# A change to a kernel

A Trainium2 kernel in raw Bass. Each change is traced through the code before it is run; then its result is given, and at the end why.

## The inputs

From the reference program:

~~~python
D_MODEL = 2048
BATCH = 1
SEQ = 256
DEPTH = 1
CONF_WIDTH = D_MODEL // 2
CONF_KERNEL = 31
SCONV_WIDTH = D_MODEL // 2
SCONV_KERNEL = 3
HEAD_DIM = 64
N_Q_HEADS = (D_MODEL // 2) // HEAD_DIM
N_KV_HEADS = 4
Q_WIDTH = N_Q_HEADS * HEAD_DIM
KV_WIDTH = N_KV_HEADS * HEAD_DIM
WINDOW = 128
BLOCK = 128
N_BRANCH = 3
D_FF = 4 * D_MODEL
RMS_EPS = 1e-6
LN_EPS = 1e-5
IN_SPLITS = (CONF_WIDTH, CONF_WIDTH,
             SCONV_WIDTH, SCONV_WIDTH, SCONV_WIDTH,
             Q_WIDTH, KV_WIDTH, KV_WIDTH,
             N_BRANCH * D_MODEL)
IN_WIDTH = sum(IN_SPLITS)
kernel_name = "hybrid_conformer_shortconv_swa_sink_block"
_drawn_inputs = setup_inputs
def setup_inputs(seed: int = 0) -> dict:
    key = jax.random.key(seed)
    ks = jax.random.split(key, 20)
    f32 = jnp.float32
    def nrm(k, shape, scale):
        return jax.random.normal(k, shape, f32) * scale
    return {
        "x": nrm(ks[0], (BATCH, SEQ, D_MODEL), 1.0),
        "norm_mix_g": 1.0 + nrm(ks[1], (DEPTH, D_MODEL), 0.02),
        "w_in": nrm(ks[2], (DEPTH, D_MODEL, IN_WIDTH), D_MODEL ** -0.5),
        "gate_b": nrm(ks[3], (DEPTH, N_BRANCH, D_MODEL), 0.02),
        "conf_dw": nrm(ks[4], (DEPTH, CONF_KERNEL, CONF_WIDTH), CONF_KERNEL ** -0.5),
        "conf_ln_g": 1.0 + nrm(ks[5], (DEPTH, CONF_WIDTH), 0.02),
        "conf_ln_b": nrm(ks[6], (DEPTH, CONF_WIDTH), 0.02),
        "w_conf_out": nrm(ks[7], (DEPTH, CONF_WIDTH, D_MODEL), CONF_WIDTH ** -0.5),
        "sconv_w": nrm(ks[8], (DEPTH, SCONV_KERNEL, SCONV_WIDTH), SCONV_KERNEL ** -0.5),
        "w_sconv_out": nrm(ks[9], (DEPTH, SCONV_WIDTH, D_MODEL), SCONV_WIDTH ** -0.5),
        "sinks": nrm(ks[10], (DEPTH, N_Q_HEADS), 0.5),
        "w_attn_out": nrm(ks[11], (DEPTH, Q_WIDTH, D_MODEL), Q_WIDTH ** -0.5),
        "w_mix_out": nrm(ks[12], (DEPTH, D_MODEL, D_MODEL), D_MODEL ** -0.5),
        "norm_ffn_g": 1.0 + nrm(ks[13], (DEPTH, D_MODEL), 0.02),
        "w_up": nrm(ks[14], (DEPTH, D_MODEL, D_FF), D_MODEL ** -0.5),
        "w_down": nrm(ks[15], (DEPTH, D_FF, D_MODEL), D_FF ** -0.5),
        "final_g": 1.0 + nrm(ks[16], (D_MODEL,), 0.02),
    }
def setup_inputs(seed=0):
    import zlib
    import numpy as np
    out = dict(_drawn_inputs(seed))
    spreads = {}
    factors = {'norm_mix_g': 2.852,
     'gate_b': 8.0,
     'conf_ln_g': 60.392,
     'conf_ln_b': 64.0,
     'sinks': 64.0,
     'norm_ffn_g': 11.644,
     'final_g': 8.469}
    for name, (base, spread) in spreads.items():
        noise = np.random.default_rng([zlib.crc32(name.encode()), seed]).standard_normal(out[name].shape)
        drawn = base * np.exp(spread * noise) if base else spread * noise
        out[name] = __import__('jax').numpy.asarray(drawn.astype(out[name].dtype))
    for name, factor in factors.items():
        out[name] = (out[name] * factor).astype(out[name].dtype)
    return out
~~~

## The kernel

This version passes the check below. Parts that the changes do not touch are left out, as marked.

~~~python
import concourse.bass as bass
from concourse import mybir
from contextlib import ExitStack
F32 = mybir.dt.float32
F32R = mybir.dt.float32r
ACT = mybir.ActivationFunctionType
ALU = mybir.AluOpType
AX = mybir.AxisListType
P = 128
D = 2048
SEQ = 256
FF = 4 * D
NT = D // P
W2 = D // 2
HT = W2 // P
TAPS = 31
TAPS3 = 3
HD = 64
HEADS = W2 // HD
KVH = 4
KVW = KVH * HD
BLK = 128
SC = 3 * BLK
MASKED = -3.0e38
RMS_EPS = 1e-6
LN_EPS = 1e-5
COLS = 256
KT = 4
ROWS = KT * P
RING = 4
LOOKAHEAD = 3
KFULL = D // ROWS
KHALF = W2 // ROWS
DCOLS = 512
DKT = KT * COLS // DCOLS
DROWS = DKT * P
KDOWN = D // DROWS
NBLK = D // DCOLS
# ... lines 39 to 42 left out
PR_GB, PR_G2, PR_G1 = 0, 48, 80
PR_LNG, PR_LNB, PR_W3, PR_DW = 128, 136, 144, 256
PR_A, PR_B = 64, 40
class Phase:
    def __init__(self, name, trips, groups, slab0, group0):
        self.name, self.trips, self.slab0, self.group0 = name, trips, slab0, group0
        self.slabs = []
        for n, size in enumerate(groups):
            self.slabs += [(n, i, size) for i in range(size)]
        self.ngroups = len(groups)
        self.nslabs = len(self.slabs)
        assert self.nslabs % RING == 0
def plan():
# ... lines 56 to 62 stand in the diff
        s, g = s + trips * ph.nslabs, g + trips * ph.ngroups
    for name, trips, groups in (("up", 4, [KFULL] * 2), ("down", NBLK // 2, [KDOWN] * 2)):
        ph = phases[name] = Phase(name, trips, groups, s, g)
        s, g = s + trips * ph.nslabs, g + trips * ph.ngroups
    return phases
PH = plan()
CHUNKS = FF // D
CHUNK_SLABS = sum(PH[name].trips * PH[name].nslabs for name in ("up", "down"))
CHUNK_GROUPS = sum(PH[name].trips * PH[name].ngroups for name in ("up", "down"))
TOTAL = PH["up"].slab0 + CHUNKS * CHUNK_SLABS
CONV_SHORT = dict(enumerate([2, 2, 2, 1, 2, 2, 2, 0, 1, 1, 1, 0]))
CONV_B = dict(enumerate([1, 1, 2, 1, 0, 2, 2, 1, 1, 1, 2, 1]))
AT = {"scores": (2, 4), "top": (2, 4), "exp": ((3, 3), (6, 6)), "norm": (4, 7), "transpose": (6, 9),
# ... lines 76 to 81 stand in the diff
            body(PH[name], c, t)
    body(PH["glu"], 0, 0)
    loop("glu", first=1)
    loop("short")
    body(PH["kv"], 0, 0)
    for t in range(PH["q"].trips):
        body(PH["q"], 0, t)
    body("v tokens", 0, 0)
    loop("B")
# ... lines 91 to 97 stand in the diff
    loop("down", first=1)
    with eng.Fori(1, CHUNKS - 1) as c:
        loop("up", c)
        loop("down", c)
    loop("up", CHUNKS - 1)
    for t in range(PH["down"].trips):
        body(PH["down"], CHUNKS - 1, t)
# ... lines 105 to 110 left out
def build(nc, x, norm_mix_g, w_in, gate_b, conf_dw, conf_ln_g, conf_ln_b, w_conf_out, sconv_w,
          w_sconv_out, sinks, w_attn_out, w_mix_out, norm_ffn_g, w_up, w_down, final_g, out):
    w_in, w_conf_out, w_sconv_out = w_in[0], w_conf_out[0], w_sconv_out[0]
    w_attn_out, w_mix_out, w_up, w_down = w_attn_out[0], w_mix_out[0], w_up[0], w_down[0]
    ctx = ExitStack()
    with ctx:
        def sb(name, shape, dt=F32):
            return ctx.enter_context(nc.sbuf_tensor(name, shape, dt))
        def sem(name):
            return ctx.enter_context(nc.semaphore(name))
# ... lines 121 to 127 stand in the diff
        PADL = TAPS - 1
        GLU_AT = HT * 2 * SEQ
        CONV_AT = GLU_AT + HT * (PADL + SEQ)
        REGION = CONV_AT + HT * SEQ
        region = sb("region", [P, REGION])
        def view(name, whole, offset, shape, dt=F32):
            return nc.alloc_sbuf_tensor_at(name, shape, dt, offset=nc.lookup_mloc(whole).addr + 4 * offset)
        z_c = view("z_c", region, 0, [P, HT, 2, SEQ], F32R)
# ... lines 136 to 148 stand in the diff
        k_dup = sb("k_dup", [P, KVH, SEQ])
        v_tok = sb("v_tok", [P, 2, KVW])
        pair = [sb(f"pair{i}", [P, 2, SEQ]) for i in range(3)]
        second = sb("second", [P, 2, SEQ])
        gate = sb("gate", [P, 2, SEQ])
        gated = sb("gated", [P, 2, (TAPS3 - 1) + SEQ])
        probs = sb("probs", [P, 2, 2, SC])
        probs_t = sb("probs_t", [P, 2, SC])
        q_now = sb("q_now", [P, 2, SEQ])
# ... lines 158 to 160 left out
        ident = sb("ident", [P, P])
        ones = sb("ones", [P, P])
        rstd = sb("rstd", [P, SEQ])
        stat = sb("stat", [P, SEQ])
        par = sb("par", [P, 512])
        sinkb = sb("sinkb", [P, HEADS])
        top = sb("top", [P, 2, 2, 2])
        neg_top = sb("neg_top", [P, 2, 2, 2])
        sink_d = sb("sink_d", [P, 2, 2, 2])
        sink_e = sb("sink_e", [P, 2, 2, 2])
# ... lines 171 to 177 stand in the diff
        hi_done, lo_done, slab_used = sem("hi_done"), sem("lo_done"), sem("slab_used")
        half_copied, half_sum, evac_done = sem("half_copied"), sem("half_sum"), sem("evac_done")
        zeroed, consts, par_t, par_ok = sem("zeroed"), sem("consts"), sem("par_t"), sem("par_ok")
        warm, rows_g_in, rows_in = sem("warm"), sem("rows_g_in"), sem("rows_in")
        x_in = [sem(f"x_in{i}") for i in range(4)]
        x_t, x_copied, x_hi, x_hi2, h_lo, x_sq = (sem(n) for n in ("x_t", "x_copied", "x_hi", "x_hi2", "h_lo", "x_sq"))
        fold1, stat1, var1, root1, rstd1 = sem("fold1"), sem("stat1"), sem("var1"), sem("root1"), sem("rstd1")
        glu_sig, glu_done, gated_done, short_step, z_b_f, z_b_hi, z_b_lo = (sem(n) for n in (
            "glu_sig", "glu_done", "gated_done", "short_step", "z_b_f", "z_b_hi", "z_b_lo"))
        conv_a, conv_b, conv_c = sem("conv_a"), sem("conv_b"), sem("conv_c")
        k_in, v_t, v_copied = sem("k_in"), sem("v_t"), sem("v_copied")
        q_ready, v_ready, s_ready, masked, top_step, exp_done, norm_step, t_ready, t_copied, o_ready, o_step = (
            sem(n) for n in ("q_ready", "v_ready", "s_ready", "masked", "top_step", "exp_done", "norm_step",
# ... lines 191 to 200 stand in the diff
        def both(t2):
# ... lines 202 to 214 stand in the diff
                if ph.name in ("B", "C", "A"):
                    b = {"A": 0, "B": 1, "C": 2}[ph.name]
                    col = t * (2 * COLS) + (n // 2) * COLS
                    if n % 2:
                        w = (w_conf_out, w_sconv_out, w_attn_out)[b]
                    else:
                        w, col = w_in, col + (C_G + b * D)
                    row = i * ROWS
# ... lines 223 to 241 stand in the diff
                    sp.dma_start(w_raw[:, k % RING], w[bass.ds(row, ROWS), bass.ds(col, COLS)]
                                 .rearrange("(a p) n -> p a n", p=P)).then_inc(raw_full[k % RING], 16)
            def trip(ph, c, t):
                if ph == "v tokens":
                    return
                for k in range(ph.nslabs):
                    if ph.name == "glu" and isinstance(t, int) and t == 0 and k == 1:
# ... lines 249 to 252 left out
                    if ph.name == "q" and k == 2 and t == 0:
                        sp.wait_ge(evac_done, PH["kv"].group0 + 1)
                        for half in range(2):
                            for odd in range(2):
                                sp.dma_start(k_dup[half * HD:(half + 1) * HD, odd:KVH:2, :],
                                             pair[0][odd * HD:(odd + 1) * HD, :, :]).then_inc(k_in, 16)
                    load_slab(ph, c, t, k)
                    if ph.name == "up" and isinstance(c, int) and c == 0 and isinstance(t, int) and t == 0 and k == 4:
                        sp.wait_ge(evac_done, PH["mix"].group0)
# ... lines 262 to 276 left out
            for i in range(4):
                b, cols = i % 2, slice((i // 2) * W2, (i // 2 + 1) * W2)
# ... lines 279 to 282 left out
        def _(pool):
# ... lines 284 to 295 left out
            def square(i):
# ... lines 297 to 299 left out
            def add(i):
# ... lines 301 to 314 left out
        def _(act):
# ... lines 316 to 325 left out
            def start_pair(i):
# ... lines 327 to 330 left out
                act.activation(h_hl[:, 2 * i, 0, :], res[:, 2 * i, :], ACT.Copy,
                               scale=par[:, PR_G1 + 2 * i:PR_G1 + 2 * i + 1]).then_inc(x_hi, 1)
# ... lines 333 to 349 left out
            def exps(t, p, e):
                act.wait_ge(top_step, t * 10 + 5 * p + 5)
                for b, cols in ((0, slice(0, BLK)), (1, slice(BLK, SC))):
                    act.activation(probs[:, p, e, cols], probs[:, p, e, cols], ACT.Exp,
                                   bias=neg_top[:, p, e, b:b + 1],
                                   accum_out=denom[:, p, e, b:b + 1]).then_inc(exp_done, 1)
                if e == 1:
                    act.activation(sink_e[:, p], sink_d[:, p], ACT.Exp).then_inc(exp_done, 1)
            def copy_t(t, p):
# ... lines 359 to 361 left out
                for e in range(2):
                    act.activation(probs_t[:, e, :], aux[2 + e][:, 0:SC], ACT.Copy).then_inc(t_copied, 1)
            def ln_square(i):
                act.wait_ge(ln_v, 6 + i)
                act.activation(glu[:, 4 * i:4 * i + 4, 0:SEQ], conv[:, 4 * i:4 * i + 4, :], ACT.Square).then_inc(ln_act, 1)
            def ln_root():
                act.wait_ge(ln_v, 12)
                act.activation(stat[:, :], stat[:, :], ACT.Sqrt).then_inc(ln_act, 1)
            def ln_sigmoid(part):
                for j in range(4 * part, 4 * part + 4):
                    act.wait_ge(ln_v, 14 + j)
                    act.activation(glu[:, j, 0:SEQ], conv[:, j, :], ACT.Sigmoid,
                                   bias=par[:, PR_LNB + j:PR_LNB + j + 1]).then_inc(ln_act, 1)
            def ln_hi(i):
                act.wait_ge(ln_v, 25 + 4 * i)
# ... lines 377 to 382 stand in the diff
                for k in range(ph.nslabs):
                    hi(ph, c, t, k)
                    n, i, size = ph.slabs[k]
                    ends = i == size - 1
                    g = group_of(ph, c, t, n)
                    if ph.name == "B":
                        if k == 0:
                            act.wait_ge(evac_done, PH["q"].group0 + 4)
                            act.activation(q_now[:, :, :], q_t[:, bass.ds(t * 2, 2), :], ACT.Copy,
                                           scale=float(HD) ** -0.5).then_inc(q_ready, 1)
                            act.wait_ge(k_in, 64)
                            act.activation(k_now[:, :, :], k_dup[:, bass.ds(t, 1), :], ACT.Copy).then_inc(q_ready, 1)
# ... lines 395 to 400 left out
                    if ends and ph.name not in ("mix", "down"):
# ... lines 402 to 405 left out
                        act.activation(second[:, :, :], acc[:, b:b + 2, SEQ:], ACT.Copy).then_inc(half_copied, 1)
                    if ph.name == "glu":
                        if isinstance(t, int) and t == 0 and k == 5:
                            act.wait_ge(var1, 1)
                            act.activation(rstd[:, :], stat[:, :], ACT.Sqrt).then_inc(root1, 1)
                        if ends and n == 1:
                            act.wait_ge(evac_done, g + 1)
                            act.activation(gate[:, :, :], pair[1][:, :, :], ACT.Sigmoid).then_inc(glu_sig, 1)
                    if ph.name == "short" and ends and n == 2:
                        act.wait_ge(z_b_f, t + 1)
                        act.activation(z_ba[:, bass.ds(t * 2, 2), 0, :], pair[2][:, :, :], ACT.Copy).then_inc(z_b_hi, 1)
                    if ph.name in ("B", "C", "A") and n % 2 and i == 0:
                        gates(ph, t, n - 1, {"A": 0, "B": 1, "C": 2}[ph.name])
                    if ph.name == "C" and t * ph.nslabs + k in LN:
                        step, *part = LN[t * ph.nslabs + k]
                        step(*part)
                    if ph.name == "A" and ends and n % 2 == 1:
                        j = t * 2 + n // 2
# ... lines 424 to 444 stand in the diff
                            act.activation(m_hl[:, bass.ds(j * 2, 2), 0, :], pair[n][:, :, :], ACT.Copy).then_inc(hid_hi, 1)
                    if ph.name == "down" and isinstance(c, int) and c == CHUNKS - 1 and ends:
                        j = 2 * t + n
                        act.wait_ge(half_sum, g + 1)
                        act.wait_ge(evac_done, g + 1)
                        for b in range(2):
# ... lines 451 to 457 stand in the diff
            act.wait_ge(rstd3, 1)
            act.wait_ge(y_gain, 8)
            for i in range(2):
                act.activation(yg_tok[:, 1, i * W2:(i + 1) * W2], yg_tok[:, 1, i * W2:(i + 1) * W2], ACT.Copy,
                               scale=tok_stat[:, 2, 1:2]).then_inc(scaled[1], 1)
        @block.vector
        def _(dve):
            def lo(ph, c, t, k):
# ... lines 466 to 470 left out
                dve.tensor_tensor(w_lo[:, q], w_raw[:, q], w_hi[:, q].bitcast(F32), ALU.subtract).then_inc(lo_done, 1)
            def prologue(s):
                dve.wait_ge(hi_done, s + 1)
                dve.tensor_tensor(w_lo[:, s], w_raw[:, s], w_hi[:, s].bitcast(F32), ALU.subtract).then_inc(lo_done, 1)
# ... lines 475 to 498 left out
            def mean_eps(dst, src, scale, eps, done):
                dve.tensor_scalar(dst, src, scale, eps, ALU.mult, ALU.add).then_inc(done, 1)
            def tap(tile, k, step, at):
                w = par[:, bass.ds(tile * TAPS + (PR_DW + k), 1)]
                src = glu[:, bass.ds(tile, 1), k:k + SEQ]
                dst = conv[:, bass.ds(tile, 1), :]
# ... lines 505 to 582 left out
            def ln_silu(part):
                for j in range(4 * part, 4 * part + 4):
                    dve.wait_ge(ln_act, 4 + j)
                    dve.scalar_tensor_tensor(conv[:, j, :], conv[:, j, :], par[:, PR_LNB + j:PR_LNB + j + 1],
                                             glu[:, j, 0:SEQ], ALU.add, ALU.mult).then_inc(ln_v, 1)
            def ln_lo(part):
                dve.wait_ge(ln_act, 12 + part)
                tiles = slice(4 * part, 4 * part + 4)
                dve.tensor_tensor(z_ba[:, tiles, 1, :], conv[:, tiles, :],
                                  z_ba[:, tiles, 0, :].bitcast(F32), ALU.subtract).then_inc(ln_v, 1)
# ... lines 593 to 599 left out
                    tap(tile, k, conv_c, done_c[0] - 1)
                    done_c[0] += 1
            def taps_b(t, k, part):
                if CONV_B[k] > part:
                    m = TAPS_SHORT + part + sum(CONV_B[m] for m in range(k))
# ... lines 605 to 610 stand in the diff
                    dve.tensor_copy(v_tok[:, :, :].rearrange("p b n -> p (b n)"), aux[2][:, :]).then_inc(v_copied, 1)
                    return
                for k in range(ph.nslabs):
                    if ph.name == "B":
                        for p in range(2):
                            if k == AT["norm"][p]:
                                normalise(t, p)
                        if k == 0:
                            dve.wait_ge(v_copied, 1)
                            dve.wait_ge(consts, 5)
                            for half in range(2):
                                dve.tensor_copy(v_now[:, :, half * HD:(half + 1) * HD],
                                                v_tok[:, :, bass.ds(t * HD, HD)]).then_inc(v_ready, 1)
# ... lines 624 to 627 left out
                    if ph.name == "glu" and isinstance(t, int) and t == 0:
                        if k == 3:
                            dve.wait_ge(stat1, 1)
                            mean_eps(stat[:, :], aux[2][:, 0:SEQ], 1.0 / D, RMS_EPS, var1)
                            dve.wait_ge(root1, 1)
                            dve.reciprocal(rstd[:, :], rstd[:, :]).then_inc(rstd1, 1)
# ... lines 634 to 649 stand in the diff
                            dve.wait_ge(glu_done, 4)
                            dve.wait_ge(par_ok, 6)
                        first = sum(CONV_SHORT[m] for m in range(k))
                        for m in range(first, first + CONV_SHORT[k]):
                            tap(t, m, conv_a, t * TAPS_SHORT + m)
                        if k in (8, 9, 10):
                            m = k - 8
                            for e in range(2):
                                src = gated[:, e, m:m + SEQ]
                                w = par[:, bass.ds(t * 2 + (PR_W3 + m * HT + e), 1)]
                                if m == 0:
                                    dve.wait_ge(gated_done, t + 1)
                                    dve.tensor_scalar(pair[1][:, e, :], src, w, None, ALU.mult).then_inc(short_step, 1)
                                else:
                                    dve.wait_ge(short_step, t * 6 + (2 * (m - 1) + e + 1))
                                    dve.scalar_tensor_tensor(pair[1][:, e, :], src, w, pair[1][:, e, :], ALU.mult,
                                                             ALU.add).then_inc(short_step, 1)
# ... lines 667 to 677 left out
                    if ph.name == "C":
# ... lines 679 to 681 left out
                        if at in LN:
                            step, *part = LN[at]
                            step(*part)
                    if not ends:
                        continue
                    dve.wait_ge(slab_used, s + 1)
                    halves = [acc[:, bank(ph, n):bank(ph, n) + 2, i * SEQ:(i + 1) * SEQ] for i in range(2)]
                    def total(dst, scale):
                        dve.wait_ge(half_copied, copies(ph, c, t, n))
# ... lines 691 to 700 stand in the diff
                            dve.wait_ge(glu_sig, t + 1)
                            dve.tensor_tensor(glu[:, bass.ds(t * 2, 2), PADL:PADL + SEQ], pair[0][:, :, :],
                                              gate[:, :, :], ALU.mult).then_inc(glu_done, 1)
                    elif ph.name == "short":
                        total(pair[n][:, :, :], both(rstd))
                        dve.wait_ge(evac_done, g + 1)
                        if n == 1:
                            dve.tensor_tensor(gated[:, :, TAPS3 - 1:], pair[0][:, :, :], pair[1][:, :, :],
                                              ALU.mult).then_inc(gated_done, 1)
                        if n == 2:
                            dve.wait_ge(short_step, t * 6 + 6)
                            dve.tensor_tensor(pair[2][:, :, :], pair[2][:, :, :], pair[1][:, :, :], ALU.mult).then_inc(z_b_f, 1)
                            dve.wait_ge(z_b_hi, t + 1)
                            dve.tensor_tensor(z_ba[:, bass.ds(t * 2, 2), 1, :], pair[2][:, :, :],
                                              z_ba[:, bass.ds(t * 2, 2), 0, :].bitcast(F32), ALU.subtract).then_inc(z_b_lo, 1)
# ... lines 716 to 720 left out
                    elif ph.name in ("B", "C", "A"):
                        j = t * 2 + n // 2
                        first = {"B": 0, "C": 16, "A": 32}[ph.name]
                        dve.wait_ge(gate_sig, j * 2 + (first + 2))
# ... lines 725 to 729 left out
                        else:
                            total(pair[1][:, :, :], gate[:, :, :])
                            dve.wait_ge(evac_done, g + 1)
                            dve.tensor_tensor(m, m, pair[1][:, :, :], ALU.add).then_inc(m_sum, 1)
                        if ph.name == "A":
# ... lines 735 to 753 stand in the diff
                        dve.wait_ge(evac_done, g + 1)
                        dve.scalar_tensor_tensor(pair[n][:, :, :], pair[n][:, :, :], 0.0, pair[n][:, :, :], ALU.max,
                                                 ALU.mult).then_inc(hid_f, 1)
                        dve.wait_ge(hid_hi, c * 8 + j + 1)
                        dve.tensor_tensor(m_hl[:, bass.ds(j * 2, 2), 1, :], pair[n][:, :, :],
                                          m_hl[:, bass.ds(j * 2, 2), 0, :].bitcast(F32), ALU.subtract).then_inc(hid_lo, 1)
# ... lines 760 to 781 stand in the diff
            dve.reciprocal(tok_stat[:, 2, :], tok_stat[:, 1, :]).then_inc(rstd3, 1)
            dve.wait_ge(rstd3, 1)
            dve.wait_ge(y_gain, 2 * NBLK)
            for i in range(2):
                dve.tensor_scalar(yg_tok[:, 0, i * W2:(i + 1) * W2], yg_tok[:, 0, i * W2:(i + 1) * W2],
                                  tok_stat[:, 2, 0:1], None, ALU.mult).then_inc(scaled[0], 1)
        @block.tensor
        def _(pe):
            def products(ph, c, t, k, act_hl):
                n, i, size = ph.slabs[k]
                s, g, q = slab_of(ph, c, t, k), group_of(ph, c, t, n), k % RING
                pe.wait_ge(lo_done, s + 1)
                if i == 0 and not (isinstance(g, int) and g < 2):
                    pe.wait_ge(evac_done, g - 1)
                b = bank(ph, n)
# ... lines 797 to 814 stand in the diff
                if i == 0:
                    pe.wait_ge(evac_done, g - 1)
                b = bank(ph, n)
                hi, lo = wide_rows(w_hi[:, q]), wide_rows(w_lo[:, q])
                for a in range(DKT):
                    kt = i * DKT + a
                    first, final = kt == 0, kt == size * DKT - 1
                    for m in range(2):
                        h_h, h_l = (m_hl[:, kt, h, m * P:(m + 1) * P] for h in range(2))
                        pe.matmul(acc[:, b + m, :], h_h, hi[:, a, :], start=first, stop=False)
                        pe.matmul(acc[:, b + m, :], h_h, lo[:, a, :], start=False, stop=False)
                        last = pe.matmul(acc[:, b + m, :], h_l, hi[:, a, :], start=False, stop=final)
                last.then_inc(slab_used, 1)
            def transposed(dst, src):
                return pe.transpose(dst, src, ident[0:src.shape[0], 0:src.shape[0]])
            def sum_over_partitions(src_done, value, done):
                pe.wait_ge(src_done, value)
                pe.matmul(aux[2][:, 0:SEQ], ones[:, :], stat[:, :] if src_done is not fold1 else merged[:, 0, :],
                          start=True, stop=True).then_inc(done, 1)
            pe.wait_ge(consts, 2)
            pe.wait_ge(rows_g_in, 16)
            transposed(aux[3][:, PR_G1:PR_G1 + NT], rows_g[:, :]).then_inc(par_t, 1)
            def transpose_x(i):
                if i % 2 == 0:
                    pe.wait_ge(x_in[i // 2], 16)
                if i >= 3:
                    pe.wait_ge(x_copied, i - 2)
# ... lines 842 to 848 stand in the diff
            def parameters():
                pe.wait_ge(rows_in, 7 * 16)
                transposed(aux[3][:, 0:PR_A], rows_a[:, :])
                transposed(aux[3][:, PR_LNG:PR_LNG + PR_B], rows_b[:, :])
                for j in range(HT):
                    at = PR_DW + j * TAPS
                    last = transposed(aux[3][:, at:at + TAPS], dw_rows[:, j * P:(j + 1) * P])
                last.then_inc(par_t, 1)
            def scores(t, p):
# ... lines 858 to 862 left out
                for b, cols in ((0, slice(0, BLK)), (1, slice(BLK, SC))):
                    for e in range(2):
                        part = slice(e * HD, (e + 1) * HD)
                        last = pe.matmul(aux[e][:, cols], q_now[part, p, b * BLK:(b + 1) * BLK],
# ... lines 867 to 869 left out
            def transposes(t, p):
                pe.wait_ge(norm_step, t * 12 + 6 * p + 6)
                for e in range(2):
                    for b in range(3):
                        cols = slice(b * BLK, (b + 1) * BLK)
                        last = transposed(aux[2 + e][:, cols], probs[:, p, e, cols])
                last.then_inc(t_ready, 1)
            def values(t, p):
# ... lines 878 to 880 left out
                for e in range(2):
# ... lines 882 to 884 left out
                    last = pe.matmul(aux[p][:, at + BLK:at + SEQ], v_now[:, 1, :], probs_t[:, e, 2 * BLK:], start=False, stop=True)
                last.then_inc(o_ready, 1)
            OPERAND = {"B": z_ba, "C": z_c, "A": z_ba}
            def trip(ph, c, t):
                if ph == "v tokens":
                    pe.wait_ge(evac_done, PH["kv"].group0 + 2)
                    for b in range(2):
                        for e in range(2):
                            last = transposed(aux[2][:, b * KVW + e * P:b * KVW + (e + 1) * P],
# ... lines 894 to 896 left out
                for k in range(ph.nslabs):
                    n, i, size = ph.slabs[k]
                    operand = h_hl
# ... lines 900 to 916 left out
                    if ph.name in ("B", "C", "A") and n % 2:
                        operand = OPERAND[ph.name]
                        if ph.name == "B":
                            pe.wait_ge(z_b_lo, 4)
                        elif ph.name == "C":
                            pe.wait_ge(o_step, 32)
                        else:
                            pe.wait_ge(ln_v, 31)
                    if ph.name == "C" and t * ph.nslabs + k == 28:
                        sum_over_partitions(ln_v, 4, ln_pe)
# ... lines 927 to 953 stand in the diff
def kernel(**inputs):
    import numpy as np
    import concourse.bacc as bacc
    from concourse.bass_utils import run_bass_kernel_spmd
# ... lines 958 to 967 left out
~~~

## The check

Each version is built for the chip and then run in the instruction-level simulator with its race detector on. The run must end, and the outputs must be finite and agree with the reference within bounds. A version can fail by a data race, a semaphore race, a deadlock, NaN or inf, wrong values, a read of memory that it has not written, or a refusal by the build. The simulator fills memory that was never written with NaN and refuses most reads of bytes that still belong to an earlier tile.

## Change 1, to the kernel above

~~~diff
--- before.py
+++ after.py
@@ -56,7 +56,7 @@
     rows = [("glu", 4, [KFULL] * 2), ("short", 4, [KFULL] * 3), ("kv", 1, [KFULL] * 2),
             ("q", 2, [KFULL] * 2),
             ("B", 4, [KFULL, KHALF] * 2), ("C", 4, [KFULL, KHALF] * 2), ("A", 4, [KFULL, KHALF] * 2),
-            ("mix", 4, [KFULL] * 2)]
+            ("mix", NBLK // 2, [KDOWN] * 2)]
     phases, s, g = {}, 0, 0
     for name, trips, groups in rows:
         ph = phases[name] = Phase(name, trips, groups, s, g)
@@ -76,6 +76,7 @@
       "copy": (6, 9), "values": (8, 11), "out": 10}
 TAPS_SHORT, TAPS_B = sum(CONV_SHORT.values()), sum(CONV_B.values())
 assert TAPS_SHORT + TAPS_B == TAPS
+MIX_T = 2
 def walk(eng, body):
     def loop(name, c=0, first=0):
         with eng.Fori(first, PH[name].trips) as t:
@@ -91,7 +92,8 @@
     for t in range(PH["C"].trips):
         body(PH["C"], 0, t)
     loop("A")
-    loop("mix")
+    for t in range(PH["mix"].trips):
+        body(PH["mix"], 0, t)
     body(PH["up"], 0, 0)
     loop("up", first=1)
     body(PH["down"], 0, 0)
@@ -121,7 +123,7 @@
         w_raw = sb("w_raw", [P, RING, KT, COLS])
         w_hi = sb("w_hi", [P, RING, KT, COLS], F32R)
         w_lo = sb("w_lo", [P, RING, KT, COLS], F32R)
-        res = sb("res", [P, NT, SEQ])
+        y_tok = sb("y_tok", [P, 2, D])
         h_hl = sb("h_hl", [P, NT, 2, SEQ], F32R)
         z_ba = sb("z_ba", [P, HT, 2, SEQ], F32R)
         merged = sb("merged", [P, NT, SEQ])
@@ -136,13 +138,12 @@
         glu = view("glu", region, GLU_AT, [P, HT, PADL + SEQ])
         conv = view("conv", region, CONV_AT, [P, HT, SEQ])
         m_hl = view("m_hl", region, 0, [P, NT, 2, SEQ], F32R)
-        x_tok = view("x_tok", region, 0, [P, 2, D])
+        res = view("res", region, 0, [P, NT, SEQ])
         dw_rows = view("dw_rows", region, GLU_AT, [TAPS, W2])
         rows_g = view("rows_g", region, CONV_AT, [NT, P])
         rows_a = view("rows_a", region, CONV_AT + P, [PR_A, P])
         rows_b = view("rows_b", region, CONV_AT + 2 * P, [PR_B, P])
-        y_tok = view("y_tok", merged, 0, [P, 2, D])
-        yg_tok = view("yg_tok", res, 0, [P, 2, D])
+        yg_tok = view("yg_tok", merged, 0, [P, 2, D])
         gf_row = view("gf_row", z_ba, 0, [P, D])
         square = view("square", z_ba, D, [P, DCOLS])
         q_t = sb("q_t", [P, HT, SEQ])
@@ -171,7 +172,8 @@
         denom = sb("denom", [P, 2, 2, 2])
         rdenom = sb("rdenom", [P, 2, 2, 2])
         tok_stat = sb("tok_stat", [P, 4, 2])
-        part_sq = sb("part_sq", [P, 2, NBLK])
+        part_sq = sb("part_sq", [P, 2, 2, NBLK])
+        mix_stat = sb("mix_stat", [P, 4, 2])
         acc = ctx.enter_context(nc.psum_tensor("acc", [P, 8, 512], F32))
         aux = [acc[:, 4 + i, :] for i in range(4)]
         raw_full = [sem(f"raw_full{i}") for i in range(RING)]
@@ -191,10 +193,11 @@
                              "t_ready", "t_copied", "o_ready", "o_step"))
         ln_v, ln_pe, ln_act = sem("ln_v"), sem("ln_pe"), sem("ln_act")
         gate_sig, m_sum, m_hi, m_lo = sem("gate_sig"), sem("m_sum"), sem("m_hi"), sem("m_lo")
-        r_hi, r_sq, r_lo, r_sum = sem("r_hi"), sem("r_sq"), sem("r_lo"), sem("r_sum")
-        fold2, stat2, var2, root2, rstd2 = sem("fold2"), sem("stat2"), sem("var2"), sem("root2"), sem("rstd2")
+        r_t, r_hi, r_sq, r_lo = sem("r_t"), sem("r_hi"), sem("r_sq"), sem("r_lo")
+        sum2, var2, root2, inv2, diag2, stat2, rstd2 = (sem(n) for n in (
+            "sum2", "var2", "root2", "inv2", "diag2", "stat2", "rstd2"))
         hid_f, hid_hi, hid_lo = sem("hid_f"), sem("hid_hi"), sem("hid_lo")
-        gf_in, y_t, y_copied, y_sq, y_gain = sem("gf_in"), sem("y_t"), sem("y_copied"), sem("y_sq"), sem("y_gain")
+        gf_in, y_sq, y_gain = sem("gf_in"), sem("y_sq"), sem("y_gain")
         sum3, var3, root3, rstd3, stored = (sem(n) for n in ("sum3", "var3", "root3", "rstd3", "stored"))
         scaled = [sem("scaled0"), sem("scaled1")]
         block = ctx.enter_context(nc.Block())
@@ -202,13 +205,15 @@
             return t2[:, None, :].to_broadcast((P, 2, SEQ))
         def wide_rows(slab):
             return slab.rearrange("p (k b) n -> p k (b n)", k=DKT)
+        def mix_t(tile):
+            return aux[tile // 2 % 4][:, tile % 2 * SEQ:(tile % 2 + 1) * SEQ]
         def bank(ph, n):
             return 2 * n if ph.ngroups == 3 else 2 * (n % 2)
         @block.sync
         def _(sp):
             def load_x(i):
                 cols = slice(i * D // 4, (i + 1) * D // 4)
-                sp.dma_start(x_tok[:, :, cols], x[0][:, cols].rearrange("(b p) n -> p b n", p=P)).then_inc(x_in[i], 16)
+                sp.dma_start(y_tok[:, :, cols], x[0][:, cols].rearrange("(b p) n -> p b n", p=P)).then_inc(x_in[i], 16)
             def load_slab(ph, c, t, k):
                 n, i, _ = ph.slabs[k]
                 s = slab_of(ph, c, t, k)
@@ -223,19 +228,19 @@
                 else:
                     w, starts = {"glu": (w_in, (C_AVAL, C_AGATE)), "short": (w_in, (C_C, C_BH, C_B)),
                                  "kv": (w_in, (C_K, C_V)), "q": (w_in, (C_Q, C_Q + COLS)),
-                                 "mix": (w_mix_out, (0, COLS)), "up": (w_up, (0, COLS)),
+                                 "mix": (w_mix_out, (0, DCOLS)), "up": (w_up, (0, COLS)),
                                  "down": (w_down, (0, DCOLS))}[ph.name]
-                    step = DCOLS * 2 if ph.name == "down" else COLS * (1 if ph.name in ("glu", "short") else 2)
+                    step = DCOLS * 2 if ph.name in ("mix", "down") else COLS * (1 if ph.name in ("glu", "short") else 2)
                     col = t * step + starts[n]
-                    row = i * ROWS
+                    row = i * (DROWS if ph.name in ("mix", "down") else ROWS)
                     if ph.name == "up":
                         col = c * D + col
                     if ph.name == "down":
-                        row = c * D + i * DROWS
+                        row = c * D + row
                 shared = ph.name in ("B", "A")
                 if not (isinstance(s, int) and s < RING or shared and k == 4):
                     sp.wait_ge(lo_done, s + (shared and k == 3) - (RING - 1))
-                if ph.name == "down":
+                if ph.name in ("mix", "down"):
                     sp.dma_start(wide_rows(w_raw[:, k % RING]), w[bass.ds(row, DROWS), bass.ds(col, DCOLS)]
                                  .rearrange("(a p) n -> p a n", p=P)).then_inc(raw_full[k % RING], 16)
                 else:
@@ -377,6 +382,13 @@
                 act.activation(z_ba[:, 4 * i:4 * i + 4, 0, :], conv[:, 4 * i:4 * i + 4, :], ACT.Copy).then_inc(ln_act, 1)
             LN = {30: (ln_square, 0), 31: (ln_square, 1), 36: (ln_root,), 39: (ln_sigmoid, 0), 41: (ln_sigmoid, 1),
                   43: (ln_hi, 0), 44: (ln_hi, 1)}
+            def mix_hi(j):
+                for m in range(4):
+                    tile = 4 * j + m
+                    if m % 2 == 0:
+                        act.wait_ge(r_t, 2 * j + m // 2 + 1)
+                    act.activation(h_hl[:, tile, 0, :], mix_t(tile), ACT.Copy,
+                                   scale=par[:, PR_G2 + tile:PR_G2 + tile + 1]).then_inc(r_hi, 1)
             def trip(ph, c, t):
                 if ph == "v tokens":
                     return
@@ -424,21 +436,22 @@
                         act.wait_ge(m_sum, j + 9)
                         act.activation(m_hl[:, bass.ds(j * 2, 2), 0, :], merged[:, bass.ds(j * 2, 2), :],
                                        ACT.Copy).then_inc(m_hi, 1)
+                    if ph.name == "mix" and i == MIX_T and t * 2 + n > 0:
+                        mix_hi(t * 2 + n - 1)
                     if ph.name == "mix" and ends:
                         j = t * 2 + n
+                        act.wait_ge(half_sum, g + 1)
                         act.wait_ge(evac_done, g + 1)
-                        for e in range(2):
-                            act.activation(h_hl[:, bass.ds(j * 2 + e, 1), 0, :], res[:, bass.ds(j * 2 + e, 1), :], ACT.Copy,
-                                           scale=par[:, bass.ds(j * 2 + (PR_G2 + e), 1)]).then_inc(r_hi, 1)
-                        act.activation(pair[n][:, :, :], res[:, bass.ds(j * 2, 2), :], ACT.Square).then_inc(r_sq, 1)
+                        for b in range(2):
+                            if j or b:
+                                act.wait_ge(r_sq, 2 * j + b)
+                            act.activation(square[:, :], y_tok[:, b, j * DCOLS:(j + 1) * DCOLS], ACT.Square,
+                                           accum_out=part_sq[:, 0, b, j:j + 1]).then_inc(r_sq, 1)
                     if ph.name == "up":
-                        if isinstance(c, int) and c == 0 and isinstance(t, int) and t == 0:
-                            act.wait_ge(y_t, k + 1)
-                            act.activation(y_tok[:, :, 2 * k * P:(2 * k + 2) * P],
-                                           aux[k % 2][:, :].rearrange("p (b n) -> p b n", b=2), ACT.Copy).then_inc(y_copied, 1)
-                        if isinstance(t, int) and t == 0 and k == 2:
+                        if isinstance(c, int) and c == 0 and isinstance(t, int) and t == 0 and k == 1:
+                            mix_hi(NBLK - 1)
                             act.wait_ge(var2, 1)
-                            act.activation(rstd[:, :], stat[:, :], ACT.Sqrt).then_inc(root2, 1)
+                            act.activation(mix_stat[:, 2, :], mix_stat[:, 1, :], ACT.Sqrt).then_inc(root2, 1)
                         if ends:
                             j = t * 2 + n
                             act.wait_ge(hid_f, c * 8 + j + 1)
@@ -451,7 +464,7 @@
                             if j or b:
                                 act.wait_ge(y_sq, 2 * j + b)
                             act.activation(square[:, :], y_tok[:, b, j * DCOLS:(j + 1) * DCOLS], ACT.Square,
-                                           accum_out=part_sq[:, b, j:j + 1]).then_inc(y_sq, 1)
+                                           accum_out=part_sq[:, 1, b, j:j + 1]).then_inc(y_sq, 1)
             walk(act, trip)
             act.wait_ge(var3, 1)
             act.activation(tok_stat[:, 1, :], tok_stat[:, 0, :], ACT.Sqrt).then_inc(root3, 1)
@@ -605,6 +618,12 @@
                     if m == TAPS_SHORT:
                         dve.wait_ge(conv_a, 4 * TAPS_SHORT)
                     tap(t, m, conv_b, None if m == TAPS_SHORT else t * TAPS_B + (m - TAPS_SHORT))
+            def mix_lo(j):
+                for m in range(4):
+                    tile = 4 * j + m
+                    dve.wait_ge(r_hi, tile + 2 - m % 2)
+                    dve.scalar_tensor_tensor(h_hl[:, tile, 1, :], mix_t(tile), par[:, PR_G2 + tile:PR_G2 + tile + 1],
+                                             h_hl[:, tile, 0, :].bitcast(F32), ALU.mult, ALU.subtract).then_inc(r_lo, 1)
             def trip(ph, c, t):
                 if ph == "v tokens":
                     dve.wait_ge(v_t, 1)
@@ -634,16 +653,25 @@
                             dve.wait_ge(rstd1, 1)
                         if k == 5:
                             parameters()
-                    if ph.name == "up" and isinstance(t, int) and t == 0:
+                    if ph.name == "mix" and i == MIX_T and t * 2 + n > 0:
+                        mix_lo(t * 2 + n - 1)
+                    if ph.name == "up" and isinstance(c, int) and c == 0 and isinstance(t, int) and t == 0:
                         if k == 0:
-                            dve.wait_ge(r_sum, 9)
-                            dve.tensor_tensor(stat[:, :], pair[2][:, 0, :], pair[2][:, 1, :], ALU.add).then_inc(fold2, 1)
+                            dve.wait_ge(r_sq, 2 * NBLK)
+                            dve.reduce_sum(mix_stat[:, 0, :], part_sq[:, 0, :, :], AX.X).then_inc(sum2, 1)
+                            dve.wait_ge(sum2, 1)
+                            mean_eps(mix_stat[:, 1, :], mix_stat[:, 0, :], 1.0 / D, RMS_EPS, var2)
                         if k == 1:
+                            mix_lo(NBLK - 1)
+                            dve.wait_ge(root2, 1)
+                            dve.reciprocal(mix_stat[:, 3, :], mix_stat[:, 2, :]).then_inc(inv2, 1)
+                            dve.wait_ge(inv2, 1)
+                            for b in range(2):
+                                dve.tensor_scalar(stat[:, b * P:(b + 1) * P], ident[:, :], mix_stat[:, 3, b:b + 1], None,
+                                                  ALU.mult).then_inc(diag2, 1)
+                        if k == 3:
                             dve.wait_ge(stat2, 1)
-                            mean_eps(stat[:, :], aux[2][:, 0:SEQ], 1.0 / D, RMS_EPS, var2)
-                        if k == 2:
-                            dve.wait_ge(root2, 1)
-                            dve.reciprocal(rstd[:, :], rstd[:, :]).then_inc(rstd2, 1)
+                            dve.tensor_copy(rstd[:, :], aux[0][:, 0:SEQ]).then_inc(rstd2, 1)
                             dve.wait_ge(rstd2, 1)
                     if ph.name == "short":
                         if k == 0:
@@ -691,10 +719,6 @@
                         dve.tensor_tensor(dst, halves[0], second[:, :, :], ALU.add).then_inc(half_sum, 1)
                         dve.wait_ge(half_sum, g + 1)
                         dve.tensor_tensor(dst, dst, scale, ALU.mult).then_inc(evac_done, 1)
-                    def add_total(dst):
-                        dve.tensor_tensor(dst, halves[0], dst, ALU.add).then_inc(half_sum, 1)
-                        dve.wait_ge(half_sum, g + 1)
-                        dve.tensor_tensor(dst, halves[1], dst, ALU.add).then_inc(evac_done, 1)
                     if ph.name in ("glu", "kv"):
                         total(pair[n][:, :, :], both(rstd))
                         if ph.name == "glu" and n == 1:
@@ -735,19 +759,6 @@
                             dve.wait_ge(m_hi, j + 1)
                             dve.tensor_tensor(m_hl[:, bass.ds(j * 2, 2), 1, :], m,
                                               m_hl[:, bass.ds(j * 2, 2), 0, :].bitcast(F32), ALU.subtract).then_inc(m_lo, 1)
-                    elif ph.name == "mix":
-                        j = t * 2 + n
-                        r = res[:, bass.ds(j * 2, 2), :]
-                        add_total(r)
-                        for e in range(2):
-                            dve.wait_ge(r_hi, j * 2 + (e + 1))
-                            dve.scalar_tensor_tensor(h_hl[:, bass.ds(j * 2 + e, 1), 1, :], res[:, bass.ds(j * 2 + e, 1), :],
-                                                     par[:, bass.ds(j * 2 + (PR_G2 + e), 1)],
-                                                     h_hl[:, bass.ds(j * 2 + e, 1), 0, :].bitcast(F32),
-                                                     ALU.mult, ALU.subtract).then_inc(r_lo, 1)
-                        dve.wait_ge(r_sq, j + 1)
-                        dve.wait_ge(r_sum, j + 1)
-                        dve.tensor_tensor(pair[2][:, :, :], pair[2][:, :, :], pair[n][:, :, :], ALU.add).then_inc(r_sum, 1)
                     elif ph.name == "up":
                         j = t * 2 + n
                         total(pair[n][:, :, :], both(rstd))
@@ -760,22 +771,18 @@
                     else:
                         j = t * 2 + n
                         cols = bass.ds(j * DCOLS, DCOLS)
-                        if isinstance(c, int) and c == 0 and isinstance(t, int) and t == 0 and n == 0:
-                            dve.wait_ge(y_copied, NT // 2)
                         for b, done in ((0, half_sum), (1, evac_done)):
                             dve.tensor_tensor(y_tok[:, b, cols], acc[:, bank(ph, n) + b, :], y_tok[:, b, cols],
                                               ALU.add).then_inc(done, 1)
-                        if isinstance(c, int) and c == CHUNKS - 1:
+                        if ph.name == "down" and isinstance(c, int) and c == CHUNKS - 1:
                             dve.wait_ge(gf_in, 16)
                             for b, done in ((0, half_sum), (1, evac_done)):
                                 dve.wait_ge(done, g + 1)
                                 dve.tensor_tensor(yg_tok[:, b, cols], y_tok[:, b, cols], gf_row[:, cols],
                                                   ALU.mult).then_inc(y_gain, 1)
-                if ph.name == "C" and t == PH["C"].trips - 1:
-                    dve.memset(pair[2][:, :, :], 0.0).then_inc(r_sum, 1)
             walk(dve, trip)
             dve.wait_ge(y_sq, 2 * NBLK)
-            dve.reduce_sum(tok_stat[:, 3, :], part_sq[:, :, :], AX.X).then_inc(sum3, 1)
+            dve.reduce_sum(tok_stat[:, 3, :], part_sq[:, 1, :, :], AX.X).then_inc(sum3, 1)
             dve.wait_ge(sum3, 1)
             mean_eps(tok_stat[:, 0, :], tok_stat[:, 3, :], 1.0 / D, RMS_EPS, var3)
             dve.wait_ge(root3, 1)
@@ -797,18 +804,22 @@
                 for a in range(KT):
                     kt = i * KT + a
                     first, final = kt == 0, kt == size * KT - 1
-                    for m in range(2):
-                        w_h, w_l = (w[:, q, a, m * P:(m + 1) * P] for w in (w_hi, w_lo))
-                        wide = (acc[:, b + m, :], w_h, act_hl[:, kt, :, :].rearrange("p h n -> p (h n)"))
-                        narrow = (acc[:, b + m, 0:SEQ], w_l, act_hl[:, kt, 0, :])
-                        if first:
-                            pe.matmul(*wide, start=True, stop=False)
-                            last = pe.matmul(*narrow, start=False, stop=False)
-                        else:
-                            pe.matmul(*narrow, start=False, stop=False)
-                            last = pe.matmul(*wide, start=False, stop=final)
+                    wide = [(acc[:, b + m, :], w_hi[:, q, a, m * P:(m + 1) * P],
+                             act_hl[:, kt, :, :].rearrange("p h n -> p (h n)")) for m in range(2)]
+                    narrow = [(acc[:, b + m, 0:SEQ], w_lo[:, q, a, m * P:(m + 1) * P],
+                               act_hl[:, kt, 0, :]) for m in range(2)]
+                    if first:
+                        for m in range(2):
+                            pe.matmul(*wide[m], start=True, stop=False)
+                        for m in range(2):
+                            last = pe.matmul(*narrow[m], start=False, stop=False)
+                    else:
+                        for m in range(2):
+                            pe.matmul(*narrow[m], start=False, stop=False)
+                        for m in range(2):
+                            last = pe.matmul(*wide[m], start=False, stop=final)
                 last.then_inc(slab_used, 1)
-            def products_down(ph, c, t, k):
+            def products_as(ph, c, t, k):
                 n, i, size = ph.slabs[k]
                 s, g, q = slab_of(ph, c, t, k), group_of(ph, c, t, n), k % RING
                 pe.wait_ge(lo_done, s + 1)
@@ -842,7 +853,7 @@
                 for e in range(2):
                     for b in range(2):
                         last = transposed(aux[i % 3][:, e * SEQ + b * P:e * SEQ + (b + 1) * P],
-                                          x_tok[:, b, (2 * i + e) * P:(2 * i + e + 1) * P])
+                                          y_tok[:, b, (2 * i + e) * P:(2 * i + e + 1) * P])
                 last.then_inc(x_t, 1)
             for i in range(6):
                 transpose_x(i)
@@ -927,27 +938,35 @@
                     if ph.name == "C" and t * ph.nslabs + k == 36:
                         sum_over_partitions(ln_v, 11, ln_pe)
                     if ph.name == "mix":
-                        operand = m_hl
-                        pe.wait_ge(m_lo, 2 * (i + 1))
+                        pe.wait_ge(m_lo, i + 1)
+                        if i == MIX_T and t * 2 + n > 0:
+                            transpose_mix(t * 2 + n - 1)
                     if ph.name == "up":
                         pe.wait_ge(r_lo, KT * (i + 1))
-                        if isinstance(t, int) and t == 0 and k == 2:
-                            sum_over_partitions(fold2, 1, stat2)
                         if isinstance(c, int) and c == 0 and isinstance(t, int) and t == 0:
-                            transpose_res(k)
+                            if k == 1:
+                                transpose_mix(NBLK - 1)
+                            if k == 3:
+                                spread_rstd()
                     if ph.name == "down":
                         pe.wait_ge(hid_lo, c * 8 + (i + 1))
-                        products_down(ph, c, t, k)
+                    if ph.name in ("mix", "down"):
+                        products_as(ph, c, t, k)
                     else:
                         products(ph, c, t, k, operand)
-            def transpose_res(j):
+            def transpose_mix(j):
+                pe.wait_ge(evac_done, PH["mix"].group0 + j + 1)
                 if j >= 2:
-                    pe.wait_ge(y_copied, j - 1)
-                for e in range(2):
+                    pe.wait_ge(r_lo, 4 * (j - 1))
+                for m in range(4):
+                    tile = 4 * j + m
                     for b in range(2):
-                        last = transposed(aux[j % 2][:, b * 2 * P + e * P:b * 2 * P + (e + 1) * P],
-                                          res[:, 2 * j + e, b * P:(b + 1) * P])
-                last.then_inc(y_t, 1)
+                        last = transposed(mix_t(tile)[:, b * P:(b + 1) * P], y_tok[:, b, tile * P:(tile + 1) * P])
+                    if m % 2:
+                        last.then_inc(r_t, 1)
+            def spread_rstd():
+                pe.wait_ge(diag2, 2)
+                pe.matmul(aux[0][:, 0:SEQ], ones[:, :], stat[:, :], start=True, stop=True).then_inc(stat2, 1)
             walk(pe, trip)
 _INS = ["x", "norm_mix_g", "w_in", "gate_b", "conf_dw", "conf_ln_g", "conf_ln_b", "w_conf_out", "sconv_w",
         "w_sconv_out", "sinks", "w_attn_out", "w_mix_out", "norm_ffn_g", "w_up", "w_down", "final_g"]
~~~

### Trace

1. Diff in order:
 - `rows`: mix becomes `NBLK // 2` trips of `[KDOWN] * 2`. `MIX_T = 2` is new, and mix is unrolled in `walk`.
 - `res` moves from its own tensor into `region` at 0. `y_tok` becomes its own tensor and takes x. `x_tok` goes, and `yg_tok` moves to `merged`.
 - `part_sq` grows and `mix_stat` is new.
 - Semaphores: `r_t, sum2, inv2, diag2` in; `r_sum, fold2, y_t, y_copied` out.
 - `mix_t` names halves of `aux` banks (acc 4..7).
 - SP: mix slabs take the down layout.
 - ACT: `mix_hi`, squares with `accum_out`, square root on `mix_stat`.
 - DVE: `mix_lo`, new rstd chain, mix joins the down evacuation; `add_total` and the `pair[2]` memset go.
 - PE: `products` reordered, `products_as` shared, `transpose_mix`, `spread_rstd`.

2. Counts. DKT = 2, DROWS = 256, KDOWN = 8, NBLK = 4. Mix is 2 trips of 16 slabs = 32, as 4 x 8 was, so `PH["up"].slab0` stands and 16 is a multiple of RING. Groups fall from 8 to 4, and `group0` of later phases follows from `plan`. `half_sum` and `evac_done` each rise by one per mix group, as `add_total` did. The helper `copies` is among unprinted lines; mix makes no `half_copied` increment before or after, and whether `copies` derives the mix groups from `PH` is not shown.

3. Weights. Slab i of group n, trip t loads rows 256i.. and columns t*1024 + n*512, 512 wide, through `wide_rows`. First: rows 0, column 0; middle t=1, n=0: column 1024; last i=7: rows 1792, column 1536. The whole 2048 x 2048 matrix is covered.

4. Mix product. `products_as` takes `m_hl[:, kt, h, m*P:(m+1)*P]` as stationary, kt = 2i + a, so the output is 128 tokens x 512 columns in bank b+m. Does `pe.wait_ge(m_lo, i + 1)` cover tiles 2i and 2i+1? Each `m_lo` increment covers `bass.ds(j * 2, 2)`, so i=0 needs 1 and i=7 needs 8; phase A gives 8. Covered. Start is set once per bank. Evacuation adds `acc[:, bank + b, :]` to `y_tok[:, b, cols]`, and `y_tok` holds x as `(b p) n -> p b n`, the same token order. One PSUM input per DVE instruction, which is legal.

5. Does `res` in region 0..4095 meet anything live? `dw_rows` starts at GLU_AT = 4096 and the `rows_*` views at 6384, so the prologue has no overlap now that x sits in `y_tok`. `z_c` overwrites `res` in phase B. The last readers of `res` make h_hl and the first statistic, both needed by the glu evacuations preceding B. No printed line reads `res` afterwards: the mix residual, the transposes and `yg_tok` have all left it. Space: one 16 KiB tensor is exchanged for another, plus 64 bytes.

6. `yg_tok` over `merged` (4096 floats each): `merged` was last read making m_hl, and PE waited `m_lo` before mix, so last-chunk writes are ordered. `square` covers z_ba floats 2048..2559. PE read z_ba in A; ACT writes only after `evac_done` of a mix group, later on the in-order PE. `gf_row` occupies 0..2047, disjoint.

7. Transpose banks. `mix_t(tile)` is aux[(tile//2)%4]: j=0 uses aux 0,1; j=1 uses 2,3; j=2 uses 0,1; j=3 uses 2,3. PE waits `r_lo` 4 for j=2 and 8 for j=3, which are the last reads of groups 0 and 1. Could ACT and DVE read one bank together? The Trainium skill's page on PSUM says two engines in one bank and quadrant collide even when both read. `mix_lo` waits `r_hi, tile + 2 - m % 2`: tiles 0 and 1 wait 2, tiles 2 and 3 wait 4, 14 and 15 wait 16. ACT has left the bank each time. Could PE write a bank while ACT reads it? `r_t` rises after both tiles of a bank, and ACT waits 2j+1 then 2j+2. The question closes on those three waits.

8. Order of queues around mix. At i=2 of group j+1, PE waits `evac_done` for group j. DVE evacuates that at group j's last slab, before it comes to `mix_lo(j)`. ACT ends group j on `evac_done`, squares, then comes to `mix_hi(j)`. PE has slabs i=0,1 issued before the transposes. No wait points forward. For j=3 the calls sit at up k=1: PE needs `r_lo` 8, already met by `mix_lo(1)`; ACT runs `mix_hi(3)`, giving `r_hi` 16, then waits `var2`, which DVE posted at k=0 from `r_sq` 8. DVE runs `mix_lo(3)`, then waits `root2`. Acyclic.

9. Up's first trip. Slab k=0 needs `r_lo` 4, k=2 needs 12 (already there), k=3 needs 16. `spread_rstd` then writes aux[0], whose last readers were j=2, `r_lo` 12. First group ends at k=3 (KFULL = 4); does `rstd` exist by then? DVE at k=3 waits `stat2`, copies aux[0], waits `rstd2`, then calls `total`. PE posts `stat2` before its k=3 products. It does exist.

10. Value of rstd. `part_sq[:, 0, b, j]` gets 8 sums; reduction gives [P,2]; /D + eps, root, reciprocal into `mix_stat[:, 3, b]`. `ident` times that per-partition scalar is diagonal; ones-matmul gives 1/rms of token in each column on every partition. Same-engine reads have `sum2`, `inv2`, `rstd2` waits, which matters because the skill's VectorE page says program order does not make a read after write safe.

11. `products` reorder. First tile: wide on both banks with start, then narrow on both; later narrow then wide, stop on wide. Each bank still has its own start covering all 512 columns before its narrow. `slab_used` hangs on the last matmul, and matmuls complete in order.

12. `y_tok` hazards. The first down group adds into columns that PE transposed and ACT squared; DVE has waited `r_hi` 16 (behind `r_t`) and `r_sq` 8. First `square` write in down has no `r_sq` wait, but ACT's earlier `var2` wait follows `r_sq` 8.
 DVE's `mix_lo` uses `i` and `n`; the line that unpacks them for DVE is not printed, though `n` and `ends` are used there by passing code.

13. Weighing: no printed line gives an unordered access, a wrong index or a cycle. The riskiest new access is DVE's `mix_t` read against ACT in the same bank, closed by `dve.wait_ge(r_hi, tile + 2 - m % 2)`. Residual doubt sits in the unprinted `copies` and unpacking lines. The forecast is a pass.

Verdict before the run: it passes the check (chance of passing: 85 in 100).

### Result

The version passed the check. It also gave the right result on a Trainium2 chip.

## Why change 1 passed

A near version failed with a data race:

~~~text
PsumBankConflict: PSUM bank conflict (core 0): DVE READ(acc) and the earlier Activation READ(acc) both use PSUM bank 4, partitions 0-31, and nothing orders them: the earlier instruction is Activation instruction #499 and engine DVE is only synchronized with Activation instructions through #498.
Prior Instruction I-2390 : ACT Activation out=[dt.float32r@h_hl_set+512:[[8192, 128], [1, 256]]] in=[dt.float32@acc_set+2304:[[4096, 128], [1, 256]], 0, dt.float32@par_set+49:[[512, 128], [1, 1]], 0] func=ActivationFunctionType.Copy  update:S[r_hi]++1
[cut]
~~~

From that version to this one:

~~~diff
--- before.py
+++ after.py
@@ -622,5 +622,5 @@
                 for m in range(4):
                     tile = 4 * j + m
-                    dve.wait_ge(r_hi, tile + 1)
+                    dve.wait_ge(r_hi, tile + 2 - m % 2)
                     dve.scalar_tensor_tensor(h_hl[:, tile, 1, :], mix_t(tile), par[:, PR_G2 + tile:PR_G2 + tile + 1],
                                              h_hl[:, tile, 0, :].bitcast(F32), ALU.mult, ALU.subtract).then_inc(r_lo, 1)
~~~

It holds because DVE never reads a PSUM bank that ACT is still reading. `mix_t` puts an even tile and the following odd tile into the two halves of one `aux` bank, and both `mix_hi` (ACT) and `mix_lo` (DVE) read them. The wait `dve.wait_ge(r_hi, tile + 2 - m % 2)` makes DVE wait 2 for tiles 0 and 1, 4 for tiles 2 and 3, and 16 for tiles 14 and 15, so ACT has finished both halves first.

The near version waited `r_hi, tile + 1`, so DVE began tile 0 at 1. Its message names that case. The ACT read at `acc_set+2304` is the second half of bank 4, `par_set+49` is `PR_G2` + 1, and `h_hl_set+512` is tile 1. DVE was ordered only through #498, one short of #499. The DVE tile is not printed; tile 0 is likely.

Different columns do not help: the Trainium skill's PSUM page says reads by two engines in one bank and quadrant collide, and the message applies the same rule. PE stays out through `r_t` before the reads and `r_lo, 4 * (j - 1)` before reuse. The near version on a chip: not run.

The trace in hindsight. The forecast was right. Step 7 decided it: it asked whether ACT and DVE could read one bank together, computed the waits 2, 4 and 16, and closed the question on them, exactly where the near version failed. Recounted: 32 mix slabs, 4 groups, `m_lo` reaching 8, `r_sq` 8, `r_lo` 8 before the last transposes, 64 added bytes.

Step 2 (`copies`) and step 12 (the DVE unpacking of `i`) left doubts on unprinted lines, and the pass settles both for the simulator, with the correct chip result beside it. Step 5 also leans on unprinted lines for the early readers of `res`.

To carry over. When two engines read tiles that share a PSUM bank and quadrant, check that the second engine's wait covers the first engine's reads of every tile there, except reads that are themselves ordered behind the second engine's, and not just the tile it takes itself.
